# A change to a kernel

A Trainium2 kernel in raw Bass. Each change is traced through the code before it is run; then its result is given, and at the end why.

## The inputs

From the reference program:

~~~python
D_MODEL = 2048
BATCH = 1
SEQ = 256
DEPTH = 1
GRID_W = 64
N_META = 16
EPS = 1e-6
NEG_INF = -1e30
NA_HEADS = 8
NA_HEAD_DIM = 128
NA_WIN_ROWS = 8
NA_WIN_COLS = 16
NA_COL_BLOCK = 16
NA_KEY_COLS = NA_COL_BLOCK + NA_WIN_COLS
MLA_HEADS = 8
MLA_Q_RANK = 512
MLA_KV_RANK = 256
MLA_NOPE_DIM = 128
MLA_ROPE_DIM = 64
MLA_V_DIM = 128
MLA_QK_DIM = MLA_NOPE_DIM + MLA_ROPE_DIM
ROPE_THETA = 10000.0
Q_BLOCK = 128
D_FF = 5632
CONV_W = 3
NA_WIDTH = NA_HEADS * NA_HEAD_DIM
MLA_WIDTH = MLA_HEADS * MLA_V_DIM
D_MIX = NA_WIDTH + MLA_WIDTH
IN_COLS = 3 * NA_WIDTH + MLA_Q_RANK + MLA_KV_RANK + MLA_ROPE_DIM
IN_SPLITS = [NA_WIDTH, 2 * NA_WIDTH, 3 * NA_WIDTH, 3 * NA_WIDTH + MLA_Q_RANK, 3 * NA_WIDTH + MLA_Q_RANK + MLA_KV_RANK]
HEAD_DIM = 128
MOBA_HEADS = 8
MOBA_BLOCK = 256
MOBA_TOPK = 3
MOBA_Q_CHUNK = 32
SB_HEADS = 8
SB_Q_BLOCK = 128
POOL_WINDOWS = (2, 4, 8, 16)
POOL_GROUPS = len(POOL_WINDOWS)
POOL_GROUP = 256
POOL_WIDTH = POOL_GROUP * POOL_GROUPS
N_BRANCH = 3
def setup_inputs(seed=0):
    out = dict(first_inputs(seed))
    for name, value in second_inputs(seed + 1).items():
        if name != "x":
            out[name + "_2"] = value
    return out
def setup_inputs(seed=0):
    import zlib
    import numpy as np
    out = dict(_drawn_inputs(seed))
    spreads = {}
    factors = {'conv_b': 8.0,
     'norm_mix_2': 6.208,
     'norm_ffn_2': 17.829,
     'pool_scale_2': 8.0,
     'norm_final_2': 7.919,
     'rel_bias_2': 4.884}
    for name, (base, spread) in spreads.items():
        noise = np.random.default_rng([zlib.crc32(name.encode()), seed]).standard_normal(out[name].shape)
        drawn = base * np.exp(spread * noise) if base else spread * noise
        out[name] = __import__('jax').numpy.asarray(drawn.astype(out[name].dtype))
    for name, factor in factors.items():
        out[name] = (out[name] * factor).astype(out[name].dtype)
    return out
~~~

## The kernel

This version passes the check below. Parts that the changes do not touch are left out, as marked.

~~~python
from contextlib import ExitStack
import numpy as np
import concourse.bass as bass
from concourse import mybir
F32 = mybir.dt.float32
F32R = mybir.dt.float32r
ACT = mybir.ActivationFunctionType
ALU = mybir.AluOpType
AX_X = mybir.AxisListType.X
P = 128
D = 2048
DB = D // P
META = 16
SEQ = 256
L = META + SEQ
Q0 = META - 2
NQ = L - Q0
QT = 3
QR = NQ // QT
# ... lines 20 to 41 left out
SQ = 32
# ... lines 43 to 61 left out
def chunks_behind(at, j=0):
    return at.n + j if isinstance(at, At) else at.i * at.chunks + (at.first.n + j)
def groups_behind(at, per, j=0):
# ... lines 65 to 75 left out
def build(nc, hT, wts, vecs, ident, ones, tril, triu, cos_sin, na_bias, moba_bias,
          inv_count, final_row, out):
    NCH = wts.shape[0]
    with ExitStack() as ctx:
        def sb(name, shape, dt=F32):
            return ctx.enter_context(nc.sbuf_tensor(name, shape, dt))
        def sem(name):
            return ctx.enter_context(nc.semaphore(name))
# ... lines 84 to 106 left out
        def at(name, offset, shape, dt=F32):
            return nc.alloc_sbuf_tensor_at(name, shape, dt, offset=arena + offset)
# ... lines 109 to 115 left out
        knope = at("knope", 47872, [P, HEADS, L])
        vmla = at("vmla", 56576, [P, HEADS, L])
        kpe_w = at("kpe_w", 56576, [P, DB, 2 * ROPE], F32R)
        qnope = at("qnope", 65280, [P, HEADS, L])
# ... lines 120 to 122 left out
        ones_r = at("ones_r", 90496, [P, P], F32R)
        tril_r = at("tril_r", 91008, [P, P], F32R)
        sbsh = at("sbsh", 91520, [P, 3 * P], F32R)
        T0 = 73984
        sq2 = at("sq2", T0, [P, 2, L])
        sq_lo = at("sq_lo", T0, [P, 2, L], F32R)
# ... lines 129 to 136 stand in the diff
        vt = at("vt", T0 + 7616, [P, 3, P])
        sx = at("sx", T0 + 9152, [P, 3, L])
        pt = at("pt", T0 + 12416, [P, 3, NQ])
        sqr = at("sqr", T0 + 12416, [ROPE, L])
        qg = at("qg", T0 + 13504, [ROPE, L])
        osq = at("osq", T0 + 14592, [P, NQ])
        oq = at("oq", T0, [P, 4, NQ])
        mq = at("mq", T0, [P, 3, SEQ])
# ... lines 145 to 158 left out
        bias2 = at("bias2", T0 + 4352, [P, 2, SEQ])
# ... lines 160 to 181 left out
        msum = at("msum", T0, [P, 4, 2, GC])
# ... lines 183 to 185 left out
        ms = at("ms", T0 - 4 * DB * SEQ, [P, 2, DB, SEQ], F32R)
# ... lines 187 to 198 left out
        aux = ctx.enter_context(nc.psum_tensor("aux", [P, 4, 512], F32))
        cos_s, sin_s, kpe, kpe_sq = (tab[:, k, :] for k in range(4))
        kpe_g = quad_b[0:ROPE, 3, :]
        raw_landed = [sem(f"raw_landed{s}") for s in range(RING)]
        hi_ready, lo_ready = sem("hi_ready"), sem("lo_ready")
        chunk_used = sem("chunk_used")
        block_done = sem("block_done")
        bank_free = sem("bank_free")
        group_out = sem("group_out")
        vec_landed, consts_landed, eps_ready = sem("vec_landed"), sem("consts_landed"), sem("eps_ready")
        gains_landed, ones_landed = sem("gains_landed"), sem("ones_landed")
        half_hi_ready = sem("half_hi_ready")
        pair_landed = [sem(f"pair_landed{b}") for b in range(DB // 2)]
        warm_ready = sem("warm_ready")
        cq_scaled = sem("cq_scaled")
        xh_ready = sem("xh_ready")
        sq_ready, sq_used = sem("sq_ready"), sem("sq_used")
        x_ready = sem("x_ready")
        ss_ready, ss_sum, rs_ready = sem("ss_ready"), sem("ss_sum"), sem("rs_ready")
        lat_hi, lat_ready, lat_sum, lat_rs = sem("lat_hi"), sem("lat_ready"), sem("lat_sum"), sem("lat_rs")
        lat_added = sem("lat_added")
        silu_in, silu_out = sem("silu_in"), sem("silu_out")
        act_hi, act_ready, act_turned = sem("act_hi"), sem("act_ready"), sem("act_turned")
        bias_landed, bias_free = sem("bias_landed"), sem("bias_free")
        tables_landed = sem("tables_landed")
        pool_step, pool_ready = sem("pool_step"), sem("pool_ready")
        tri_ready = sem("tri_ready")
        root_sum = sem("root_sum")
        yb_hi, yb_ready = sem("yb_hi"), sem("yb_ready")
        m_sum, m_hi, m_ready = sem("m_sum"), sem("m_hi"), sem("m_ready")
        last_sum, last_turned = sem("last_sum"), sem("last_turned")
# ... lines 230 to 237 stand in the diff
                self.sx, self.pt, self.vt, self.osq, self.small, self.ss = sx, pt, vt, osq, small, ss
                self.kind, self.rows, self.tiles, self.keys, self.scale = kind, rows, tiles, keys, scale
                self.nq = rows * tiles
                windows = windows or [(0, (t + 1) * rows if kind == "moba" else keys) for t in range(tiles)]
                last = max(end for _, end in windows)
                self.kt = [(k // key_rows, k, min(key_rows, last - k)) for k in range(0, last, key_rows)]
                self.s = S[kind]
                self.starts = [a for a, _ in windows]
                self.spans = [b - a for a, b in windows]
                self.kt_of = [[(kt, k - a, min(nk, b - k)) for kt, k, nk in self.kt if a <= k < b] for a, b in windows]
                if kind == "na":
                    self.kt = [(kt, k, P) for kt, k, _ in self.kt]
                    self.kt_of = [[(kt, k, P) for kt, k, _ in tiles] for tiles in self.kt_of]
            def whole(self):
                return len(set(self.spans)) == 1
            def parts(self):
                return [(slice(0, self.tiles), self.keys)] if self.whole() else \
                    [(slice(t, t + 1), n) for t, n in enumerate(self.spans)]
        NA = Att("na", QR, QT, L, P, float(P) ** -0.5, sx_na, pt_na, vt_na, osq_na, small_na, ss_na, NA_WINDOWS)
        MLA = Att("mla", QR, QT, L, KR, 1.0, sx, pt, vt, osq, small, ss)
        MOBA = Att("moba", P, SEQ // P, SEQ, P, float(P) ** -0.5, sx, pt,
# ... lines 259 to 279 left out
        WIDE_FFN = 4
        WIDE_DOWN = WIDE_FFN + 11
        WIDE_IN2 = WIDE_DOWN + 4
        WIDE_IN2S = WIDE_IN2 + 4
        WIDE_MERGEA = WIDE_IN2S + 6
        WIDE_OUT2 = WIDE_MERGEA
        assert nc.sbuf_base <= arena
# ... lines 287 to 292 stand in the diff
        def in_columns(ap):
            return ap.rearrange("p (c r) -> p c r", r=ROWS)
        def both_ends(ap):
            return ap.rearrange("p (b m) -> p b m", m=META)[:, ::NA_KEYS // META - 1, :]
        def twice(ap):
            return ap.unsqueeze(1).to_broadcast([P, 2, META])
        def flat(ap):
            return ap.rearrange("p e n -> p (e n)")
# ... lines 301 to 306 left out
        def bank(ob, n, rows=slice(0, P), first=0):
# ... lines 308 to 327 left out
        def _(sp):
# ... lines 329 to 373 left out
        def _(pool):
# ... lines 375 to 388 left out
            pool.wait_ge(MOBA.s["done"], HEADS + 1)
            pool.dma_start(tril_s[:], tril).then_inc(tables_landed, 16)
            pool.wait_ge(group_out, WIDE_MERGEA)
            pool.wait_ge(SB["done"], HEADS)
# ... lines 393 to 417 left out
        def _(act):
            def high_part(at, j):
# ... lines 420 to 423 left out
                if is_rope_keys(at, j):
                    act.activation(kpe_w[:, :, 0:ROPE], rope_keys(slot_of(at, j)), ACT.Copy).then_inc(hi_ready, 1)
                    return
                act.activation(whi[:, slot_of(at, j), :], raw[:, slot_of(at, j), :], ACT.Copy).then_inc(hi_ready, 1)
# ... lines 428 to 430 left out
            def inv_rms(dst, src, n_features, wait, wait_n, done):
# ... lines 432 to 434 left out
                act.activation(dst, dst, ACT.Exp, scale=-0.5).then_inc(done, 1)
            def residual(at, b0, gain, cols, dst_cols, chunks, evicted, done=2):
# ... lines 437 to 439 left out
                for ob in range(4):
                    act.activation(xh[:, bass.ds(b0 + ob, 1), dst_cols], h[:, bass.ds(b0 + ob, 1), cols],
                                   ACT.Copy, scale=vec[:, bass.ds(b0 + (VEC[gain] + ob), 1)]).then_inc(xh_ready, 1)
                n = cols.stop - cols.start
                act.activation(quad_b[:, :, 0:n], h[:, bass.ds(b0, 4), cols], ACT.Square).then_inc(sq_ready, 1)
            def exponentials(a, hd):
                act.wait_ge(a.s["sx"], hd + 1)
# ... lines 447 to 452 left out
                last.then_inc(a.s["exp"], 1)
            def copy_transposed(a, hd):
                act.wait_ge(a.s["pt"], hd + 1)
                r = a.kt[0][2]
                if a is not MOBA:
                    act.activation(a.pt[0:r, 0:2, 0:a.nq], aux[0:r, 0:2, 0:a.nq], ACT.Copy).then_inc(a.s["ptc"], 1)
# ... lines 459 to 461 left out
                last.then_inc(a.s["ptc"], 1)
            def copy_values_transposed(a):
                r, r2 = a.kt[0][2], a.kt[2][2]
                if a is NA:
                    act.activation(flat(a.vt), aux[:, 3, 0:3 * P], ACT.Copy).then_inc(a.s["vt"], 1)
                    return
                act.activation(flat(a.vt[0:r, 0:2, :]), aux[0:r, 3, 0:2 * P], ACT.Copy)
                act.activation(a.vt[0:r2, 2, :], aux[0:r2, 3, 2 * P:3 * P], ACT.Copy).then_inc(a.s["vt"], 1)
            def outputs(a, hd, dst, gain):
                act.wait_ge(a.s["pv"], hd + 1)
# ... lines 472 to 478 left out
            def mla_squares(hd):
# ... lines 480 to 485 left out
                last.then_inc(MLA.s["sqn"], 1)
            def mla_value_copy(hd):
                if hd == 0:
                    act.wait_ge(bank_free, 4 + 4 * (AT_KVUP.g + 3))
                act.activation(vc[:], flat(vmla[:, bass.ds(hd, 1), :]), ACT.Copy).then_inc(MLA.s["vc"], 1)
            def mla_squares_high(hd):
                act.wait_ge(MLA.s["sqa"], hd + 1)
                act.activation(sq_hi[:], sq2[:], ACT.Copy).then_inc(MLA.s["sqh"], 1)
            def mla_rope_squares(hd):
                if hd >= ROUNDED:
                    act.activation(sqr[:], flat(qrope[:, bass.ds(hd, 1), :]), ACT.Square)
                act.activation(qg[:], flat(qrope[:, bass.ds(hd, 1), :]), ACT.Copy,
                               scale=vec[0:ROPE, VEC["q_rope_g"]:VEC["q_rope_g"] + 1]).then_inc(MLA.s["sq"], 1)
            def mla_rope_high(hd):
                act.wait_ge(MLA.s["rt"], hd + 1)
                act.activation(krs[0:ROPE], krt[:], ACT.Copy)
                for half in (slice(0, ROPE), slice(ROPE, P)):
                    last = act.activation(qrh[half], sqr[:, Q0:L], ACT.Copy)
                last.then_inc(MLA.s["rh"], 1)
            def na_squares(hd):
                act.wait_ge(bank_free, 4 + 4 * (AT_QKV.g + 3 * (hd // 4) + 2))
                act.activation(sq2_na[:], qkv[:, 0:2 * HEADS, :].rearrange("p (s e) n -> p s e n", e=HEADS)
                               [:, :, hd, :], ACT.Square).then_inc(NA.s["sq"], 1)
            def na_values(hd):
# ... lines 510 to 512 left out
                act.activation(both_ends(vc_na[:, 0:NA_KEYS]), twice(v[:, 0:META]), ACT.Copy).then_inc(NA.s["vc"], 1)
# ... lines 514 to 544 left out
            for ob in range(4):
# ... lines 546 to 549 left out
                act.activation(halves(quad_a[:, ob, Q0:L]), bank(ob, NQ), ACT.Copy).then_inc(bank_free, 1)
            high_part(AT_CKV, 0)
            inv_rms(rstd[:], aux[:, 3, 0:L], D, ss_sum, 1, rs_ready)
            def latent(at, k0, blocks, gain, c0):
                act.wait_ge(bank_free, groups_behind(at, 4, 4 + 4))
                for k in range(blocks):
                    act.activation(lath[:, k0 + k, c0:L], quad_a[:, k, c0:L], ACT.Copy,
# ... lines 557 to 561 left out
            latent(AT_CQ, 0, CQB, VEC["cq_g"], Q0).then_inc(lat_hi, 1)
            high_parts(AT_CKV, CC + 1, 3)
            inv_rms(rs_a[:, Q0:L], aux[:, 3, Q0:L], CQB * P, lat_sum, 1, lat_rs)
            high_parts(AT_QUP, 2)
            latent(AT_CKV, CQB, CKVB, VEC["ckv_g"], 0)
            act.activation(kpe_g, kpe, ACT.Copy, scale=vec[0:ROPE, VEC["k_rope_g"]:VEC["k_rope_g"] + 1])
# ... lines 568 to 573 left out
            act.activation(ones_1[:], ones_s[:], ACT.Copy)
# ... lines 575 to 580 left out
            for j in range(6 * CD):
                hd, step = j // 6, j % 6
                na = hd - 4
                if step == 0:
# ... lines 585 to 587 left out
                        outputs(MLA, hd - 1, mixbh, VEC["out_g"] + HEADS)
                    mla_rope_squares(hd)
                    if na >= 0:
                        inv_rms(sq2_na[:], aux[:, 0:2, 0:L], P, NA.s["sums"], na + 1, NA.s["rs"])
                    high_part(AT_QKV, j)
                    if na >= 0:
                        na_values(na)
# ... lines 595 to 602 stand in the diff
                    if na >= 0:
                        act.wait_ge(NA.s["vtp"], na + 1)
                        copy_values_transposed(NA)
                        mla_rope_high(hd)
                        exponentials(NA, na)
                elif step == 3:
                    high_part(AT_QKV, j)
# ... lines 610 to 624 left out
            for hd in range(4, HEADS):
# ... lines 626 to 628 left out
                inv_rms(sq2_na[:], aux[:, 0:2, 0:L], P, NA.s["sums"], hd + 1, NA.s["rs"])
# ... lines 630 to 635 left out
                if hd == 4:
                    inv_rms(rs_b[:, 0:NQ], aux[:, 3, Q0:L], HEADS * P, ss_sum, 2, rs_ready)
# ... lines 638 to 640 left out
                act.wait_ge(NA.s["vtp"], hd + 1)
# ... lines 642 to 647 left out
            act.activation(osq_na[:], aux[:, 3, Q0:L], ACT.Ln, scale=1.0 / (HEADS * P), bias=eps_s[:, 0:1])
# ... lines 649 to 651 left out
            residual(AT_OUTA, 0, "ffn_g", slice(Q0, L), slice(Q0, L), CH, 1)
            with act.Fori(1, 4) as i:
                residual(Turn(AT_OUTA, i, CH, 1), i * 4, "ffn_g", slice(Q0, L), slice(Q0, L), CH, i + 1)
            def norm_in_first_group(at, k, done=0):
                high_parts(at, CD - 1, done)
                inv_rms(rstd[:], aux[:, 3, 0:L], D, ss_sum, k, rs_ready)
                high_part(at, CD - 1)
            def roots_of(sums, count):
                act.wait_ge(sums, count)
# ... lines 661 to 671 left out
            def product_high(i):
                act.wait_ge(group_out, i + (WIDE_FFN + 1))
                act.activation(acth[:, bass.ds(i * 4, 4), :], turned[:], ACT.Copy).then_inc(act_hi, 1)
# ... lines 675 to 717 left out
            def values_by_token(at, dst):
                act.wait_ge(block_done, groups_behind(at, 3, 1))
                for t in range(2):
                    if t == 1:
                        act.wait_ge(chunk_used, chunks_behind(at, CD))
                    act.activation(dst[:, :, t * P:(t + 1) * P].rearrange("p (s e) d -> p s e d", e=2), token_values(t),
                                   ACT.Copy, scale=roots[:, t:t + 1]).then_inc(bank_free, 2)
# ... lines 725 to 729 left out
            def moba_head(at, i, by_token):
                act.activation(mq[:], qkvu[:, 0:3 * HEADS, :].rearrange("p (s e) n -> p s e n", e=HEADS)
                               [:, :, bass.ds(i, 1), :].rearrange("p s e n -> p s (e n)"), ACT.Copy)\
                    .then_inc(MOBA.s["qk"], 1)
                for j in range(CD):
# ... lines 735 to 739 left out
                    elif j == 5:
                        act.wait_ge(MOBA.s["pv"], i + 1)
                        act.activation(flat(yah[:, bass.ds(i, 1), :]), aux[:, 3, 0:SEQ], ACT.Copy).then_inc(MOBA.s["out"], 1)
# ... lines 743 to 755 left out
            act.wait_ge(MOBA.s["done"], HEADS + 1)
            act.wait_ge(tables_landed, 48)
            act.activation(ones_r[:], ones_s[:], ACT.Copy)
            act.activation(tril_r[:], tril_s[:], ACT.Copy).then_inc(tri_ready, 1)
            with act.Fori(0, 4) as i:
                at = Turn(AT_MERGEA, i, CD + CH, 2)
                for j in range(CD + CH):
# ... lines 763 to 776 left out
                    elif j in (3, CD + 2):
                        act.wait_ge(SB["u"], hd + 1)
                        act.activation(sbl[:], sbz[:], ACT.Exp).then_inc(SB["exp"], 1)
                    elif step == 5:
                        act.wait_ge(SB["pv"], hd + 1)
                        act.activation(flat(ych[:, bass.ds(hd, 1), :]), aux[:, 3, 0:SEQ], ACT.Copy).then_inc(SB["out"], 1)
# ... lines 783 to 785 left out
                    if j in (2, CD):
                        act.wait_ge(SB["sp"], hd + 1)
                        act.activation(sbsh[:], sbs[:], ACT.Copy).then_inc(SB["sh"], 1)
# ... lines 789 to 810 left out
            with act.Fori(0, 3) as i:
# ... lines 812 to 814 left out
                act.activation(mh[:, bass.ds(i * 4, 4), :], turned[:], ACT.Copy).then_inc(m_hi, 1)
# ... lines 816 to 830 left out
            def turned_high(i):
                act.wait_ge(act_turned, i + 1)
                act.activation(acth[:, bass.ds(i * 4, 4), :], turned[:], ACT.Copy).then_inc(act_hi, 1)
# ... lines 834 to 864 left out
            def scaled(t, k):
                yk = y[:, t, k * GC:(k + 1) * GC]
                return act.activation(yk, yk, ACT.Copy, scale=y_root[:, t:t + 1]).then_inc(out_act, 1)
# ... lines 868 to 885 left out
        def _(dve):
            def low_part(at, j):
                j += AHEAD
                dve.wait_ge(hi_ready, chunks_behind(at, j + 1))
                if is_rope_keys(at, j):
                    dve.tensor_tensor(kpe_w[:, :, ROPE:2 * ROPE], rope_keys(slot_of(at, j)),
                                      kpe_w[:, :, 0:ROPE].bitcast(F32), ALU.subtract).then_inc(lo_ready, 1)
                    return
                dve.tensor_tensor(wlo[:, slot_of(at, j), :], raw[:, slot_of(at, j), :],
                                  whi[:, slot_of(at, j), :].bitcast(F32), ALU.subtract).then_inc(lo_ready, 1)
# ... lines 896 to 924 left out
            def turn_over(src, dst, first, last):
                for n in range(first, last):
                    a, c = n // 4 * SQ, n % 4
                    done = dve.transpose(dst[c * SQ:(c + 1) * SQ].rearrange("p e (t n) -> p t e n", t=2)[:, :, :, a:a + SQ],
# ... lines 929 to 961 left out
            def scaled_scores(a, hd, bias=None, bias_ready=None):
                R, T, K = a.rows, a.tiles, a.keys
                dve.wait_ge(a.s["scores"], hd + 1)
                if bias is None:
                    dve.tensor_reduce(a.small[0:R, 0, 0:T], aux[0:R, 0:T, 0:K], AX_X, ALU.max, negate=True)\
                        .then_inc(a.s["sx"], 1)
                    return
                dve.wait_ge(*bias_ready)
                for t, n in a.parts():
                    last = dve.scalar_tensor_tensor(a.sx[0:R, t, 0:n], aux[0:R, t, 0:n], a.scale, bias[0:R, t, 0:n],
# ... lines 972 to 974 left out
                for t, n in a.parts():
                    last = dve.tensor_reduce(a.small[0:R, 0, t], a.sx[0:R, t, 0:n], AX_X, ALU.max, negate=True)
                last.then_inc(a.s["sx"], 1)
            def probabilities(a, hd):
                R, T, K = a.rows, a.tiles, a.keys
                dve.wait_ge(a.s["exp"], hd + 1)
                dve.reciprocal(a.small[0:R, 2, 0:T], a.small[0:R, 1, 0:T])
                dve.drain()
                for t, n in enumerate(a.spans):
                    last = dve.tensor_scalar(a.sx[0:R, t, 0:n], a.sx[0:R, t, 0:n], a.small[0:R, 2, t:t + 1], None,
                                             ALU.mult)
                last.then_inc(a.s["p"], 1)
            def copy_transposed(a, hd):
                dve.wait_ge(a.s["pt"], hd + 1)
                r, q = a.kt[2][2], 2 * QR if a is NA else 0
                dve.tensor_copy(a.pt[0:r, 2, q:a.nq], aux[0:r, 2, q:a.nq]).then_inc(a.s["ptd"], 1)
            def outputs(a, hd, hi, lo, gain):
                dve.wait_ge(a.s["out"], hd + 1)
                scale = vec[:, bass.ds(hd + gain, 1)]
                if a is NA:
                    dve.scalar_tensor_tensor(lo[:, hd, 0:2], aux[:, 3, 0:2], scale, hi[:, hd, 0:2].bitcast(F32),
                                             ALU.mult, ALU.subtract)
                    dve.scalar_tensor_tensor(by_column(lo[:, hd, 2:NQ]), in_columns(aux[:, 3, 2:NQ]), scale,
                                             by_column(hi[:, hd, 2:NQ].bitcast(F32)), ALU.mult, ALU.subtract)
                else:
                    dve.scalar_tensor_tensor(flat(lo[:, bass.ds(hd, 1), 0:NQ]), aux[:, 3, 0:NQ], scale,
                                             flat(hi[:, bass.ds(hd, 1), 0:NQ]).bitcast(F32), ALU.mult, ALU.subtract)
                dve.tensor_tensor(a.ss[:, Q0:L], a.ss[:, Q0:L], a.osq[:], ALU.add).then_inc(a.s["done"], 1)
# ... lines 1003 to 1016 left out
            def add_key_rope_squares(hd):
                dve.wait_ge(MLA.s["sqn"], hd + 1)
                dve.tensor_tensor(sq2[0:ROPE, 1, :], sq2[0:ROPE, 1, :], kpe_sq, ALU.add)
            def add_query_rope_squares(hd):
                dve.wait_ge(MLA.s["sq"], hd + 1)
                dve.tensor_tensor(sq2[0:ROPE, 0, :], sq2[0:ROPE, 0, :], sqr[:], ALU.add).then_inc(MLA.s["sqa"], 1)
            def add_rope_squares(hd):
                dve.wait_ge(MLA.s["sqn"], hd + 1)
                dve.tensor_tensor(sq2[0:ROPE, 1, :], sq2[0:ROPE, 1, :], kpe_sq, ALU.add)
                dve.tensor_tensor(sq2[ROPE:P, 0, :], sq2[ROPE:P, 0, :], rope_sq, ALU.add).then_inc(MLA.s["sqa"], 1)
            def mla_squares_low(hd):
                dve.wait_ge(MLA.s["sqh"], hd + 1)
                dve.tensor_tensor(sq_lo[:], sq2[:], sq_hi[:].bitcast(F32), ALU.subtract).then_inc(MLA.s["sql"], 1)
            def mla_normed(hd):
                dve.wait_ge(MLA.s["rs"], hd + 1)
                dve.scalar_tensor_tensor(qn[:, 0:NQ], flat(qnope[:, bass.ds(hd, 1), Q0:L]),
                                         vec[:, VEC["q_nope_g"]:VEC["q_nope_g"] + 1], sq2[:, 0, Q0:L],
                                         ALU.mult, ALU.mult)
                dve.scalar_tensor_tensor(kn[:], flat(knope[:, bass.ds(hd, 1), :]),
                                         vec[:, VEC["k_nope_g"]:VEC["k_nope_g"] + 1], sq2[:, 1, :],
                                         ALU.mult, ALU.mult).then_inc(MLA.s["qk"], 1)
            def mla_rope_normed(hd):
                dve.tensor_tensor(krt[:], kpe, sq2[0:ROPE, 1, :], ALU.mult)
                dve.drain()
                dve.tensor_tensor(sqr[:, Q0:L], sqr[:, Q0:L], sq2[0:ROPE, 0, Q0:L], ALU.mult).then_inc(MLA.s["rt"], 1)
            def mla_rope_low(hd):
                dve.wait_ge(MLA.s["rh"], hd + 1)
                dve.tensor_tensor(krs[ROPE:P], krt[:], krs[0:ROPE].bitcast(F32), ALU.subtract)
                dve.tensor_tensor(qrl[0:ROPE], sqr[:, Q0:L], qrh[0:ROPE].bitcast(F32), ALU.subtract)\
                    .then_inc(MLA.s["rl"], 1)
            def na_normed(hd):
                dve.wait_ge(NA.s["rs"], hd + 1)
                q, k, rq, rk = qkv[:, hd, :], qkv[:, HEADS + hd, :], sq2_na[:, 0, :], sq2_na[:, 1, :]
                gq, gk = (vec[:, VEC[g]:VEC[g] + 1] for g in ("na_q_g", "na_k_g"))
                dve.scalar_tensor_tensor(qn_na[:, 0:2], q[:, Q0:META], gq, rq[:, Q0:META], ALU.mult, ALU.mult)
                dve.scalar_tensor_tensor(in_columns(qn_na[:, 2:NQ]), by_column(q[:, META:L]), gq, by_column(rq[:, META:L]),
                                         ALU.mult, ALU.mult)
                dve.scalar_tensor_tensor(both_ends(kn_na[:]), twice(k[:, 0:META]), gk, twice(rk[:, 0:META]),
                                         ALU.mult, ALU.mult)
                dve.scalar_tensor_tensor(in_columns(kn_na[:, META:L]), by_column(k[:, META:L]), gk, by_column(rk[:, META:L]),
# ... lines 1057 to 1062 stand in the diff
            dve.drain()
            dve.sem_inc(bank_free, 4)
            dve.sem_inc(eps_ready, 1)
            for a in (MLA, NA, MOBA):
                dve.sem_inc(a.s["done"], 1)
            dve.wait_ge(gains_landed, 16)
            def fold_squares(pair):
# ... lines 1070 to 1074 left out
            for j in range(CD):
                for b in (2 * j, 2 * j + 1):
                    dve.wait_ge(xh_ready, b + 1)
                    last = dve.scalar_tensor_tensor(xl[:, b, :], h[:, b, :],
                                                    vec[:, VEC["mix_g"] + b:VEC["mix_g"] + b + 1],
                                                    xh[:, b, :].bitcast(F32), ALU.mult, ALU.subtract)
# ... lines 1081 to 1097 left out
            for ob in range(4):
                last = dve.tensor_tensor(quad_a[:, ob, Q0:L], quad_a[:, ob, Q0:L], rstd[:, Q0:L], ALU.mult)
# ... lines 1100 to 1103 left out
            for k in range(CQB):
                last = dve.scalar_tensor_tensor(latl[:, k, Q0:L], quad_a[:, k, Q0:L],
                                                vec[:, VEC["cq_g"] + k:VEC["cq_g"] + k + 1],
                                                lath[:, k, Q0:L].bitcast(F32), ALU.mult, ALU.subtract)
            last.then_inc(lat_ready, 1)
            dve.tensor_tensor(quad_b[:, 0:2, Q0:L], quad_b[:, 0:2, Q0:L], quad_b[:, 2:4, Q0:L], ALU.add)
            dve.drain()
            dve.tensor_tensor(quad_b[:, 0, Q0:L], quad_b[:, 0, Q0:L], quad_b[:, 1, Q0:L], ALU.add).then_inc(lat_added, 1)
# ... lines 1112 to 1117 left out
            for part, rows in ((kpe, slice(0, ROPE)), (kpe_sq, slice(ROPE, P))):
# ... lines 1119 to 1122 left out
            for g in range(3):
# ... lines 1124 to 1130 left out
                if g < 2:
# ... lines 1132 to 1139 left out
                    if g == 0:
                        dve.wait_ge(lat_hi, 2)
                        for k in range(CKVB):
                            last = dve.scalar_tensor_tensor(latl[:, CQB + k, :], quad_a[:, k, :],
                                                            vec[:, VEC["ckv_g"] + k:VEC["ckv_g"] + k + 1],
                                                            lath[:, CQB + k, :].bitcast(F32), ALU.mult, ALU.subtract)
                        last.then_inc(lat_ready, 1)
                    continue
                for ob in range(4):
                    wait_block(at, 2, ob)
                    for half, rows in enumerate((slice(0, ROPE), slice(ROPE, P))):
                        last = dve.tensor_tensor(halves(qrope[:, 2 * ob + half, Q0:L]), bank(ob, NQ, rows),
                                                 halves(rs_a[rows, Q0:L]), ALU.mult)
                    last.then_inc(bank_free, 1)
            for g in range(4):
# ... lines 1155 to 1157 left out
                times_rms(at, 1, lambda ob: (knope if g < 2 else vmla)[:, 4 * (g % 2) + ob, :], slice(0, L), rs_b)
# ... lines 1159 to 1163 left out
            for j in range(6 * CD):
# ... lines 1165 to 1169 left out
                def evict_group():
                    if j % CD == CD - 1:
                        half, part = divmod(j // CD, 3)
                        c0 = 0 if part else Q0
                        times_rms(AT_QKV.past(j - CD + 1, j // CD), CD,
                                  lambda ob: qkv[:, part * HEADS + 4 * half + ob, c0:L], slice(c0, L))
                if step == 0:
# ... lines 1177 to 1184 left out
                    else:
                        dve.wait_ge(MLA.s["sq"], hd + 1)
# ... lines 1187 to 1191 left out
                elif step == 1:
# ... lines 1193 to 1196 left out
                    rope_first = j % CD == CD - 1 and na < 0
                    if rope_first:
                        dve.wait_ge(MLA.s["rs"], hd + 1)
                        mla_rope_normed(hd)
                    mla_normed(hd)
                    if j % CD == CD - 1 and na >= 0:
# ... lines 1203 to 1214 stand in the diff
                            dve.memset(sx_na[0:QR, t, NA.spans[t]:2 * P], 0.0)
                    if na >= 0:
                        scaled_scores(NA, na, bias, (bias_landed, (na + 1) * 16))
                        mla_rope_low(hd)
                    behind = j % CD == 0 and na >= 0
                    low_part(AT_QKV, j - 1 if behind else j)
# ... lines 1221 to 1241 left out
            def add_to_h(hd):
                dve.drain()
                hq = h[:, 4 * (hd - 4):4 * (hd - 3), Q0:L]
# ... lines 1245 to 1305 left out
            def gated_products(following, i):
# ... lines 1307 to 1316 left out
                dve.tensor_tensor(actl[:, bass.ds(i * 4, 4), :], turned[:],
                                  acth[:, bass.ds(i * 4, 4), :].bitcast(F32), ALU.subtract).then_inc(act_ready, 1)
# ... lines 1319 to 1369 left out
            def moba_head(at, i, by_token):
                for j in range(CD):
# ... lines 1372 to 1376 left out
                    elif j == 5:
                        dve.wait_ge(MOBA.s["out"], i + 1)
                        dve.tensor_tensor(flat(yal[:, bass.ds(i, 1), :]), aux[:, 3, 0:SEQ],
                                          flat(yah[:, bass.ds(i, 1), :]).bitcast(F32), ALU.subtract)\
                            .then_inc(MOBA.s["done"], 1)
# ... lines 1382 to 1395 left out
            def masked_exponentials(hd):
                dve.wait_ge(SB["exp"], hd + 1)
# ... lines 1398 to 1401 left out
            with dve.Fori(0, 4) as i:
                start = Turn(AT_MERGEA, i, CD + CH, 2)
                for j in range(CD + CH):
# ... lines 1405 to 1421 left out
                    if j in (1, CD):
                        dve.wait_ge(SB["sh"], hd + 1)
                        dve.tensor_tensor(sbsl[:], sbs[:], sbsh[:].bitcast(F32), ALU.subtract).then_inc(SB["sl"], 1)
                    elif j in (3, CD + 2):
                        dve.wait_ge(SB["cum"], hd + 1)
                        dve.tensor_tensor(sbz[:], sbz[:], aux[:, 2, 0:SBN], ALU.subtract).then_inc(SB["u"], 1)
                    elif j == 4:
                        masked_exponentials(hd)
                    elif step == 5:
                        dve.wait_ge(SB["out"], hd + 1)
                        dve.tensor_tensor(flat(ycl[:, bass.ds(hd, 1), :]), aux[:, 3, 0:SEQ],
                                          flat(ych[:, bass.ds(hd, 1), :]).bitcast(F32), ALU.subtract).then_inc(SB["done"], 1)
# ... lines 1434 to 1457 left out
            with dve.Fori(0, 3) as i:
# ... lines 1459 to 1467 left out
                dve.tensor_tensor(ml[:, bass.ds(i * 4, 4), :], turned[:], mh[:, bass.ds(i * 4, 4), :].bitcast(F32),
                                  ALU.subtract).then_inc(m_ready, 1)
# ... lines 1470 to 1496 left out
            def turned_parts(at, i):
# ... lines 1498 to 1504 left out
                dve.tensor_tensor(actl[:, bass.ds(i * 4, 4), :], turned[:], acth[:, bass.ds(i * 4, 4), :].bitcast(F32),
                                  ALU.subtract).then_inc(act_ready, 1)
# ... lines 1507 to 1575 left out
        def _(pe):
# ... lines 1577 to 1660 left out
            def transpose_probabilities(a, hd):
# ... lines 1662 to 1666 left out
                last.then_inc(a.s["pt"], 1)
            def weigh_values(a, hd):
                pe.wait_ge(a.s["ptc"], hd + 1)
                if len(a.kt) > 2:
                    pe.wait_ge(a.s["ptd"], hd + 1)
                if a is NA:
# ... lines 1673 to 1677 left out
                    product(2, 2 * QR, NQ, False, True).then_inc(a.s["pv"], 1)
# ... lines 1679 to 1683 left out
                last.then_inc(a.s["pv"], 1)
# ... lines 1685 to 1727 left out
            for _ in range(WARM):
                pe.matmul(aux[:, 0, 0:L], vc[:, 0:P], vc[:], start=True, stop=True)
# ... lines 1730 to 1738 left out
            for kt in range(DB):
                if kt == DB // 2:
                    pe.wait_ge(lat_added, 1)
                    pe.wait_ge(rs_ready, 1)
                    pe.matmul(aux[:, 3, Q0:L], ones_s[:], quad_b[:, 0, Q0:L], start=True, stop=True).then_inc(lat_sum, 1)
# ... lines 1744 to 1758 left out
            def mla_sums(hd):
                if hd < ROUNDED:
                    pe.wait_ge(MLA.s["sql"], hd + 1)
                else:
                    pe.wait_ge(MLA.s["sqa"], hd + 1)
                pe.wait_ge(MLA.s["done"], hd + 1)
                for k in range(2):
                    if hd < ROUNDED:
                        pe.matmul(aux[:, k, 0:L], ones_1[:], sq_hi[:, k, :], start=True, stop=False)
                        pe.matmul(aux[:, k, 0:L], ones_1[:], sq_lo[:, k, :], start=False, stop=True)
                    else:
                        pe.matmul(aux[:, k, 0:L], ones_s[:], sq2[:, k, :], start=True, stop=True)
                pe.wait_ge(MLA.s["vc"], hd + 1)
# ... lines 1772 to 1779 stand in the diff
                    last = pe.matmul(aux[0:QR, t, 0:L], qrl[:, t * QR:(t + 1) * QR], krs[:], start=False, stop=True)
                last.then_inc(MLA.s["scores"], 1)
            def na_sums(hd):
                pe.wait_ge(NA.s["sq"], hd + 1)
                for s in range(2):
                    last = pe.matmul(aux[:, s, 0:L], ones_s[:], sq2_na[:, s, :], start=True, stop=True)
                last.then_inc(NA.s["sums"], 1)
            def na_scores(hd):
                pe.wait_ge(NA.s["qk"], hd + 1)
                for t in range(QT):
                    a, n = NA.starts[t], NA.spans[t]
                    last = pe.matmul(aux[0:QR, t, 0:n], qn_na[:, t * QR:(t + 1) * QR], kn_na[:, a:a + n], start=True, stop=True)
                last.then_inc(NA.s["scores"], 1)
            def na_values(hd):
                pe.wait_ge(NA.s["vc"], hd + 1)
                pe.wait_ge(NA.s["done"], hd + 1)
                transpose_values(vc_na, NA.kt).then_inc(NA.s["vtp"], 1)
            for j in range(6 * CD):
# ... lines 1798 to 1803 left out
                if step == 0:
                    if na >= 0:
                        pe.wait_ge(NA.s["rs"], na + 1)
                    mla_sums(hd)
                elif step == 1 and na >= 0:
                    pe.wait_ge(MLA.s["rs"], hd + 1)
                    na_scores(na)
                    pe.wait_ge(MLA.s["vt"], hd + 1)
                    na_values(na)
                elif step == 2:
                    if na >= 0:
                        pe.wait_ge(NA.s["sx"], na + 1)
                    mla_scores(hd)
                elif step == 3 and na >= 0:
                    pe.wait_ge(MLA.s["exp"], hd + 1)
# ... lines 1819 to 1823 left out
                elif step == 5:
                    if na >= 0:
                        pe.wait_ge(NA.s["done"], na + 2)
                    if hd == HEADS - 1:
                        pe.wait_ge(MLA.s["ptc"], hd + 1)
                        pe.wait_ge(MLA.s["ptd"], hd + 1)
# ... lines 1830 to 1833 left out
            for hd in range(4, HEADS):
# ... lines 1835 to 1839 left out
                for j in range(CH):
                    chunk(at, j, CH, xq(mixbh), xq(mixbl), NQ, halfway=finish_head if j == 3 else None)
                    if j == 0:
                        na_scores(hd)
                        pe.wait_ge(MLA.s["done"], HEADS + 1)
# ... lines 1845 to 1850 left out
            for j in range(CH):
                pe.wait_ge(NA.s["done"], 2 * j + 3)
# ... lines 1853 to 1885 left out
            def moba_head(at, i, by_token):
                for j in range(CD):
# ... lines 1888 to 1891 left out
                    if j == 0:
                        pe.wait_ge(MOBA.s["qk"], i + 1)
                        pe.wait_ge(MOBA.s["done"], i + 1)
                        for t, n in enumerate(MOBA.spans):
                            last = pe.matmul(aux[:, t, 0:n], mq[:, 0, t * P:(t + 1) * P], mq[:, 1, 0:n], start=True, stop=True)
                        last.then_inc(MOBA.s["scores"], 1)
# ... lines 1898 to 1905 left out
            pe.wait_ge(MOBA.s["done"], HEADS + 1)
            pe.wait_ge(bank_free, 4 * AT_MERGEA.g + 1)
            with pe.Fori(0, 4) as i:
                start = Turn(AT_MERGEA, i, CD + CH, 2)
                for j in range(CD + CH):
# ... lines 1911 to 1931 left out
                    elif step == 5:
                        pe.wait_ge(SB["a"], hd + 1)
                        pe.matmul(aux[:, 3, 0:SEQ], sbkv[:, 1, 0:P], sbl[:, 0:SEQ], start=True, stop=False)
                        pe.matmul(aux[:, 3, P:SEQ], sbkv[:, 1, P:SEQ], sbl[:, SEQ:SBN], start=False, stop=True)\
                            .then_inc(SB["pv"], 1)
# ... lines 1937 to 2153 left out
~~~

## The check

Each version is built for the chip and then run in the instruction-level simulator with its race detector on. The run must end, and the outputs must be finite and agree with the reference within bounds. A version can fail by a data race, a semaphore race, a deadlock, NaN or inf, wrong values, a read of memory that it has not written, or a refusal by the build. The simulator fills memory that was never written with NaN and refuses most reads of bytes that still belong to an earlier tile.

## Change 1, to the kernel above

~~~diff
--- before.py
+++ after.py
@@ -129,8 +129,10 @@
         sq_hi = at("sq_hi", T0 + 9152, [P, 2, L], F32R)
         ones_1 = at("ones_1", T0 + 15648, [P, P], F32R)
         rope_sq = at("rope_sq", 90496, [P, L])[ROPE:P]
-        qn = at("qn", T0 + 2176, [P, L])
-        kn = at("kn", T0 + 3264, [P, L])
+        qk = at("qk", T0 + 2176, [P, 2, L])
+        qn, kn = qk[:, 0, :], qk[:, 1, :]
+        qk_lo = at("qk_lo", T0 + 2176, [P, 2, L], F32R)
+        qk_hi = at("qk_hi", 34816, [P, 2, L], F32R)
         qrh = at("qrh", T0 + 4352, [P, NQ], F32R)
         qrl = at("qrl", T0 + 5440, [P, NQ], F32R)
         vc = at("vc", T0 + 6528, [P, L])
@@ -230,8 +232,9 @@
         row_landed, y_squared, y_times_g = sem("row_landed"), sem("y_squared"), sem("y_times_g")
         half_done, half_added, half_squared = sem("half_done"), sem("half_added"), sem("half_squared")
         root_out, out_act, out_dve, stored = sem("root_out"), sem("out_act"), sem("out_dve"), sem("stored")
-        STEPS = ("sqn", "sq", "sqa", "sqh", "sql", "vc", "sums", "rs", "qk", "rt", "rh", "rl", "vtp", "vt", "scores", "sx", "exp", "p", "pt", "ptc", "ptd", "pv", "out", "done")
-        S = {k: {s: sem(f"{k}_{s}") for s in STEPS} for k in ("na", "mla", "moba")}
+        STEPS = ("sqn", "sq", "sqa", "sqh", "sql", "qkh", "qkl", "vc", "sums", "rs", "qk", "rt", "rh", "rl", "vtp", "vt", "scores", "sx", "exp", "p", "pt", "ptc", "ptd", "pv", "out", "done")
+        MLA_STEPS = ("sqn", "sqa", "sqh", "sql", "qkh", "qkl", "rt", "rh", "rl")
+        S = {k: {s: sem(f"{k}_{s}") for s in STEPS if k == "mla" or s not in MLA_STEPS} for k in ("na", "mla", "moba")}
         SB = {s: sem(f"sb_{s}") for s in ("copy", "z", "zs", "ln", "sp", "sh", "sl", "cum", "u", "exp", "a", "pv", "out", "done")}
         class Att:
             def __init__(self, kind, rows, tiles, keys, key_rows, scale, sx, pt, vt, osq, small, ss, windows=None):
@@ -287,6 +290,7 @@
         assert AT_END.n + RING == NCH
         NCONST = 2 * 16
         ROUNDED = 4
+        ROUNDED_SCORES = (0, 2, 3)
         MOBA_TURNS = ((0, 4, False), (4, 6, True), (6, HEADS, False))
         def by_column(ap):
             return ap.rearrange("p (r c) -> p c r", r=ROWS)
@@ -595,8 +599,12 @@
                 elif step == 1:
                     inv_rms(sq2[:], aux[:, 0:2, 0:L], MLA_QK, MLA.s["sums"], hd + 1, MLA.s["rs"])
                     copy_values_transposed(MLA)
+                    if hd in ROUNDED_SCORES:
+                        act.wait_ge(MLA.s["qk"], hd + 1)
+                        act.activation(qk_hi[:], qk[:], ACT.Copy).then_inc(MLA.s["qkh"], 1)
+                        mla_rope_high(hd)
                     high_part(AT_QKV, j)
-                    if na < 0:
+                    if na < 0 and hd not in ROUNDED_SCORES:
                         mla_rope_high(hd)
                 elif step == 2:
                     high_part(AT_QKV, j)
@@ -1057,6 +1065,7 @@
                                          ALU.mult, ALU.mult).then_inc(NA.s["qk"], 1)
             dve.memset(vc[:], 0.0).then_inc(warm_ready, 1)
             dve.memset(eps_s[:], EPS)
+            dve.memset(qn[:, NQ:L], 0.0)
             dve.memset(qrl[ROPE:P].bitcast(F32), 0.0)
             for q in (qnope[:, :, 0:Q0], qrope[:, :, 0:Q0], qkv[:, 0:HEADS, 0:Q0]):
                 dve.memset(q, 0.0)
@@ -1203,12 +1212,13 @@
                         evict_group()
                     if not rope_first:
                         mla_rope_normed(hd)
-                    if rope_first:
+                    if hd in ROUNDED_SCORES:
+                        dve.wait_ge(MLA.s["qkh"], ROUNDED_SCORES.index(hd) + 1)
+                        dve.tensor_tensor(qk_lo[:], qk[:], qk_hi[:].bitcast(F32), ALU.subtract).then_inc(MLA.s["qkl"], 1)
+                    if na < 0:
                         mla_rope_low(hd)
                     if na < 0 or j % CD < CD - 1:
                         low_part(AT_QKV, j)
-                    if na < 0 and not rope_first:
-                        mla_rope_low(hd)
                 elif step == 2:
                     if na == 0:
                         for t in range(1, QT):
@@ -1772,8 +1782,16 @@
                 transpose_values(vc, MLA.kt).then_inc(MLA.s["sums"], 1)
             def mla_scores(hd):
                 pe.wait_ge(MLA.s["qk"], hd + 1)
-                for t in range(QT):
-                    pe.matmul(aux[0:QR, t, 0:L], qn[:, t * QR:(t + 1) * QR], kn[:], start=True, stop=False)
+                if hd in ROUNDED_SCORES:
+                    pe.wait_ge(MLA.s["qkl"], ROUNDED_SCORES.index(hd) + 1)
+                    for t in range(QT):
+                        q = slice(t * QR, (t + 1) * QR)
+                        pe.matmul(aux[0:QR, t, 0:L], qk_hi[:, 0, q], qk_hi[:, 1, :], start=True, stop=False)
+                        pe.matmul(aux[0:QR, t, 0:L], qk_hi[:, 0, q], qk_lo[:, 1, :], start=False, stop=False)
+                        pe.matmul(aux[0:QR, t, 0:L], qk_lo[:, 0, q], qk_hi[:, 1, :], start=False, stop=False)
+                else:
+                    for t in range(QT):
+                        pe.matmul(aux[0:QR, t, 0:L], qn[:, t * QR:(t + 1) * QR], kn[:], start=True, stop=False)
                 pe.wait_ge(MLA.s["rl"], hd + 1)
                 for t in range(QT):
                     pe.matmul(aux[0:QR, t, 0:L], qrh[:, t * QR:(t + 1) * QR], krs[:], start=False, stop=False)
~~~

### Trace

1. The hunks, in order.
- Buffers: `qn`, `kn` become views of one `qk` [P, 2, L] at T0 + 2176; new `qk_lo` (F32R) on the same bytes; new `qk_hi` (F32R) at offset 34816.
- Semaphores: `qkh`, `qkl` added; nine steps exist only for "mla".
- Constant `ROUNDED_SCORES = (0, 2, 3)`.
- ScalarE step 1: copy `qk` to `qk_hi` after `MLA.s["qk"]`, increment `qkh`; `mla_rope_high` moves ahead of `high_part` for those heads.
- VectorE prologue: `dve.memset(qn[:, NQ:L], 0.0)`.
- VectorE step 1: `qk_lo = qk - qk_hi` after `qkh`, increment `qkl`; `mla_rope_low` moves ahead of `low_part` when `na < 0`.
- TensorE `mla_scores`: three F32R matmuls per tile into aux banks 0 to 2 after `qkl`.

2. Layout. L = 272, NQ = 258, QR = 86, one row is 1088 bytes. `qk` covers T0 + 2176 to T0 + 4352; `qk[:, 1, :]` starts at T0 + 3264, the old `kn` address, and ends where `qrh` begins. `qk_hi` covers 34816 to 36992, below `knope` at 47872. Which tensors own 34816 to 36992 is in lines left out; that overlap cannot be settled from the printed lines.

3. Semaphores. Before: 24 x 3 = 72. After: 26 + 17 + 17 = 60. Does NA or MOBA use a removed name? The printed uses of `NA.s` are sq, vc, sums, rs, qk, vtp, vt, scores, sx, exp, p, pt, ptc, ptd, pv, out, done: 17 names, exactly those kept. The printed MOBA uses (qk, scores, pv, out, done) lie among them, and `dve.sem_inc(a.s["done"], 1)` uses a kept name. No missing key appears.

4. Counts. `qkh` and `qkl` each rise once for hd 0, 2, 3, to 1, 2, 3. The waits use `ROUNDED_SCORES.index(hd) + 1`: 1, 2, 3. Can the increment for hd 2 meet the wait for hd 0? ScalarE's copy for hd 2 waits on `qk` >= 3, which VectorE raises after passing its `qkh` >= 1 wait. VectorE's `qkl` increment for hd 2 follows `rs` >= 3, which follows `sums` >= 3, raised by TensorE after `mla_scores(0)`. Each wait has one increment that meets it. `rh` still rises once per head: inside the new branch for 0, 2, 3, in the old branch for hd 1, in step 2 for hd 4 to 7.

5. Is there a cycle in step 1? For hd 0 (j = 1): ScalarE runs `inv_rms` (rs = 1), `copy_values_transposed`, waits qk >= 1, copies (qkh = 1), waits rt >= 1, raises rh = 1, then `high_part`. VectorE waits rs >= 1, raises qk = 1, raises rt = 1, waits qkh >= 1, raises qkl = 1, waits rh >= 1, raises rl = 1, then `low_part` waits on `hi_ready`. Both `qk` and `rt` are raised before VectorE waits on ScalarE's `qkh` and `rh`, and `high_part` and `low_part` come last on their sides. With `rope_first`, `mla_rope_normed` merely precedes `mla_normed`, and the same holds. For hd 1, ScalarE runs `high_part`, then `mla_rope_high`; VectorE now waits rh >= 2 before `low_part`. A cycle would need `high_part` at j = 7 to depend on `low_part` at j = 7; its waits are in lines 420 to 423, left out. For hd 0, 2, 3 no such dependence arises, since `rh` precedes `high_part`.

6. Who writes `qk` before ScalarE reads all of it? `mla_normed` writes `qn[:, 0:NQ]` and `kn[:]`; columns 258 to 271 of row 0 come from the new memset. The memset precedes `dve.drain()` in the prologue, and the read follows `qk` >= 1. The increment sits on the `kn` write, the second of two VectorE instructions; the Trainium skill page "PSUM — Partial Sum Buffer" states that VectorE's queue is strict FIFO and that an update attached to an engine instruction fires at its completion. The first read, hd 0, finds every byte written under the name `qk`.

7. Second trip. At hd 0, `dve.tensor_tensor(qk_lo[:], qk[:], ...)` rewrites all 2176 bytes under the name `qk_lo`, including columns 258 to 271 of row 0. At hd 1, `mla_normed` rewrites `qn[:, 0:NQ]` and `kn`, and TensorE reads only columns 0 to 257 and `kn`: fresh bytes. At hd 2, `act.activation(qk_hi[:], qk[:], ACT.Copy)` reads columns 258 to 271 under the name `qk`, last written under `qk_lo`; the memset is not repeated. Does this count as another tile's data? These are raw tensors placed by offset, with no pool release. The kernel has a similar crossing: `inv_rms(sq2[:], ...)` writes all of `sq2` after `sq_lo`, so each read there follows a write under its own name; that case therefore does not settle this one. In value the bytes hold 0 - 0 = 0.0, written and finite, and no matmul reads them (q ends at 258). The printed lines show no earlier tile whose lifetime has ended; a refusal remains a possibility, first at hd 2.

8. Ordering of the in-place subtract. It reads `qk`, written by `mla_normed` on the same engine; the chain qk, ScalarE copy, qkh orders it by semaphore, and also places the overwrite after ScalarE's read. Input and output coincide exactly, and both inputs start at partition 0. TensorE reads `qk_lo` and `qk_hi` after `qkl`. Next overwrite: `mla_normed(hd + 1)` waits `rs` >= hd + 2, behind `sums`, raised by the transposes issued after `mla_scores(hd)`; the page "TensorE: Matmul & The Clock Gate" states that matmuls complete in program order. ScalarE's next `qk_hi` write follows `qk` >= 3, later still.

9. Legality and values. `qk_hi` is produced by an ACT Copy into F32R and `qk_lo` by a VectorE subtract into F32R, so both matmul operands are written as F32R. Shapes: lhsT [128, 86], rhs [128, 272], output 272 fp32 within one bank of 512. Each bank t gets one `start=True`, then two adds, then the rope products, with `stop=True` on the last; banks 0, 1, 2 are separate, so no group clears another's bits. The sum is qh·kh + qh·kl + ql·kh; only the low-by-low term is dropped, second order in the rounding. Aux accesses start after the same waits plus `qkl`, so no bank access moves earlier.

10. Weighing. Counts, ordering and accumulation close on printed lines. Two points stay open besides the hd 1 cycle of step 5: the tail columns read as `qk` at hd 2 after a `qk_lo` write, and the unseen neighbours of offset 34816. Neither is shown to fail. The riskiest new access is `act.activation(qk_hi[:], qk[:], ACT.Copy)`, closed for order by `act.wait_ge(MLA.s["qk"], hd + 1)` and for content by `dve.memset(qn[:, NQ:L], 0.0)`. The forecast is a pass, with a refused read or an overlap race as the likelier failures.

Verdict before the run: it passes the check (chance of passing: 62 in 100).

### Result

The version read memory that it had not written, or went out of bounds.

~~~text
RuntimeError: Attempt to read data for sbuf tensor qk_70 (id: 43) accessed memory that's potentially conflicting with
  - qk_lo_71 (line 108, 
~~~

## Trying a fix

Step 7 names this fault: the refused `qk_70` read is likely ScalarE's copy at hd 2, and `qk_lo_71` owns columns 258 to 271 of row 0. Keeping `qk_lo` off those 14 columns preserves the memset for hd 2 and 3. The message is cut after line 108.

~~~diff
--- before.py
+++ after.py
@@ -1215,5 +1215,7 @@
                     if hd in ROUNDED_SCORES:
                         dve.wait_ge(MLA.s["qkh"], ROUNDED_SCORES.index(hd) + 1)
-                        dve.tensor_tensor(qk_lo[:], qk[:], qk_hi[:].bitcast(F32), ALU.subtract).then_inc(MLA.s["qkl"], 1)
+                        dve.tensor_tensor(qk_lo[:, 0, 0:NQ], qn[:, 0:NQ], qk_hi[:, 0, 0:NQ].bitcast(F32), ALU.subtract)
+                        dve.tensor_tensor(qk_lo[:, 1, :], kn, qk_hi[:, 1, :].bitcast(F32), ALU.subtract)\
+                            .then_inc(MLA.s["qkl"], 1)
                     if na < 0:
                         mla_rope_low(hd)
~~~

The tail now stays under `qk`, and `mla_normed` rewrites every other byte before each copy. TensorE reads only the bytes that the two subtracts write. `qkl` still rises once per rounded head, on the second subtract, just as `qk` rises on the second write of `mla_normed`. No space is added. The remaining risk is a later conflict over the bytes at 34816, whose owner is not printed; a pass is likelier. Chance of passing: 85 in 100.

The patched version passed the check.

The pass bears out the ownership fault and its cure: `qk_lo` no longer takes the padding columns. The pass alone does not show which instruction made the refused read. By the waits in the code it is ScalarE's copy at hd 2: VectorE's subtract at hd 2 waits for that copy's `qkh`, and the patched subtracts still work in place and are not refused. The patched version was not run on a chip. Nothing of the change is given up; each rounded head has one more VectorE instruction. Repeating the padding memset in `mla_normed` for these heads would be another place to mend (not run).

## Why change 1 failed

The rule comes from the check and its message: most reads of bytes last written under one tensor are refused under another placed on them, raw tensors included. Before the change `qn` and `kn` were separate tensors, and the printed scores matmuls read only the query columns that `mla_normed` wrote, so the padding needed no owner.

By the code a chip would not be harmed by this read (not run): the columns hold zero if the memset's zero survives to hd 0, semaphores order the accesses, and the query slices of the matmuls end at 258.

The trace in hindsight. Step 7 had the right bytes, reader and trip, then left a refusal as no more than a possibility: "These are raw tensors placed by offset, with no pool release". It assumed that the refusal needs a released tile, and weighed the harmless value 0.0 as if the refusal depended on the value read. Its own comparison pointed the other way: `inv_rms(sq2[:], ...)` rewrites all of `sq2` after `sq_lo`, and `mla_normed` does not do that for `qk`. Step 10 then closed the copy "for content by `dve.memset(qn[:, NQ:L], 0.0)`", which in the failing version could cover hd 0 only. The counts of steps 2 to 4 recount correctly (60 semaphores, 1088 bytes a row). The other open point, `qk_hi` at offset 34816, stands unchanged in the patched version, which passed.

Step 5 is also wrong in saying that at hd 1 "VectorE now waits rh >= 2 before `low_part`". With CD = 8, as the prologue loop over `(2 * j, 2 * j + 1)` implies, `rope_first` holds at j = 7, and the removed `if rope_first:` already put `mla_rope_low` ahead of `low_part` there. ScalarE's order at hd 1 is unchanged too, so the cycle that the step left open could not come from this change.

To carry over. When a change places a second tensor on the bytes of a first, check, in a loop for each later trip too, that every byte written under the second name is rewritten under the first before it is read under the first. A memset in the prologue covers padding columns only until a write under the other name takes them in.
